# A change to a kernel

A Trainium2 kernel in Tile. Each change is traced through the code before it is run; then its result is given, and at the end why.

## The inputs

From the reference program:

~~~python
D_MODEL = 1024
BATCH = 1
SEQ = 512
DEPTH = 1
GRID_W = 64
CTX_LEN = 256
D_MIX = D_MODEL
GLA_WIDTH = D_MIX // 2
POOL_WIDTH = D_MIX - GLA_WIDTH
GLA_HEADS = 4
GLA_DV = GLA_WIDTH // GLA_HEADS
GLA_DK = GLA_DV // 2
GLA_QK = GLA_HEADS * GLA_DK
GATE_RANK = 16
GATE_NORMALIZER = 16.0
GLA_CHUNK = 64
POOL_GROUPS = 4
POOL_GC = POOL_WIDTH // POOL_GROUPS
POOL_WINDOWS = (2, 4, 8, 16)
N_EXPERTS = 32
TOP_K = 4
D_FF = D_MODEL
SWIGLU_LIMIT = 7.0
SWIGLU_ALPHA = 1.702
EXPERT_BLOCK = 128
N_MOD = 6
EPS = 1e-6
D_IN = 2 * GLA_QK + 2 * GLA_WIDTH + 2 * GATE_RANK + POOL_WIDTH
SPLIT_POINTS = (GLA_QK, 2 * GLA_QK, 2 * GLA_QK + GLA_WIDTH, 2 * GLA_QK + 2 * GLA_WIDTH,
                2 * GLA_QK + 2 * GLA_WIDTH + GATE_RANK, 2 * GLA_QK + 2 * GLA_WIDTH + 2 * GATE_RANK)
DEPTH_2 = 2
MIX_WIDTH = 2 * D_MODEL
FOURIER_WIDTH = MIX_WIDTH // 2
N_FOURIER_GROUPS = 4
FOURIER_GROUP = FOURIER_WIDTH // N_FOURIER_GROUPS
ATTN_WIDTH = MIX_WIDTH - FOURIER_WIDTH
HEAD_DIM = 128
def setup_inputs(seed=0):
    out = dict(first_inputs(seed))
    for name, value in second_inputs(seed + 1).items():
        if name != "x":
            out[name + "_2"] = value
    return out
def setup_inputs(seed=0):
    import zlib
    import numpy as np
    out = dict(_drawn_inputs(seed))
    spreads = {}
    factors = {'norm_mix_w': 4.42,
     'norm_mlp_w': 2.998,
     'gla_norm_w': 7.949,
     'b_router': 4.036,
     'b_gu': 8.0,
     'b_down': 8.0,
     'even_norm_2': 6.114,
     'q_gain_2': 8.0,
     'k_gain_2': 8.0,
     'odd_norm_2': 13.984,
     'gate_a_b_2': 64.0,
     'gate_x_b_2': 62.292,
     'final_norm_2': 7.999,
     'conv_b_2': 6.208}
    for name, (base, spread) in spreads.items():
        noise = np.random.default_rng([zlib.crc32(name.encode()), seed]).standard_normal(out[name].shape)
        drawn = base * np.exp(spread * noise) if base else spread * noise
        out[name] = __import__('jax').numpy.asarray(drawn.astype(out[name].dtype))
    for name, factor in factors.items():
        out[name] = (out[name] * factor).astype(out[name].dtype)
    return out
~~~

## The kernel

This version passes the check below. Parts that the changes do not touch are left out, as marked.

~~~python
from contextlib import ExitStack
import numpy as np
import concourse.bass as bass
import concourse.tile as tile
from concourse import mybir
from concourse._compat import with_exitstack
F32 = mybir.dt.float32
F32R = mybir.dt.float32r
BF = mybir.dt.bfloat16
I32 = mybir.dt.int32
U8 = mybir.dt.uint8
AF = mybir.ActivationFunctionType
OP = mybir.AluOpType
AX = mybir.AxisListType
PSUM = bass.MemoryType.PSUM
DRAM = bass.MemoryType.DRAM
D = 1024
T = 512
NT = 4
KT = 8
# ... lines 21 to 27 stand in the diff
K_ID, K_IOTA, K_LT, K_P, K_SLOT, K_NSLOT, K_SEL = 0, 128, 256, 384, 385, 386, 388
K_COLS = 388 + 32
def constants():
    i = np.arange(128)
    same = (i[:, None] // 64) == (i[None, :] // 64)
    s, t = i[:, None], i[None, :]
    pos = i % 64
    g = 1.0 / 16.0
    a = np.zeros((128, A_COLS), np.float32)
    le, ge = same & (s <= t), same & (s >= t)
# ... lines 38 to 63 left out
        lo = w // 2
        hi = w - 1 - lo
# ... lines 66 to 84 left out
def bcast(ap, n, off=0):
    return bass.AP(tensor=ap.tensor, offset=ap.offset + off, ap=[[0, 128], [1, n]])
class Ctx:
    pass
def setup(ctx, tc, I, C, S):
    nc = S.nc = tc.nc
    S.tc, S.I, S.C = tc, I, C
    S.const = ctx.enter_context(tc.tile_pool(name="const", bufs=1, reuse_waits="tile"))
    S.dram = ctx.enter_context(tc.tile_pool(name="scratch", bufs=1, space=DRAM))
    k = S.const.tile([128, K_COLS], F32, name="cst_k")
    nc.sync.dma_start(k, C["cst_k"])
# ... lines 96 to 102 stand in the diff
def act(S, *args, **kw):
    r = S.nc.scalar.activation(*args, **kw)
    if S.act_prev is not None:
        S.tc.add_manual_dep(r.ins, S.act_prev.name,
                            mybir.DependencyInfo(mybir.DependencyClass.NoSync, mybir.DependencyReason.DATA),
                            reason="activation order")
    S.act_prev = r.ins
# ... lines 110 to 115 left out
    S.nc.vector.tensor_tensor(lo, src, hi.bitcast(F32), op=OP.subtract)
def mm3(S, ps, lh, ll, rh, rl, start, stop):
    mm = S.nc.tensor.matmul
    mm(ps, lh, rh, start=start, stop=False)
    mm(ps, lh, rl, start=False, stop=False)
    mm(ps, ll, rh, start=False, stop=stop)
# ... lines 122 to 147 stand in the diff
        n = int(np.prod(shape[1:]))
        hi = self.ppool.tile([128, self.words], F32R, name="whi", tag="hi", bufs=self.parts)
        lo = self.ppool.tile([128, self.words], F32R, name="wlo", tag="lo", bufs=self.parts)
        hv, lv = hi[:shape[0], :n], lo[:shape[0], :n]
        if len(shape) == 3:
            hv = hv.rearrange("p (a b) -> p a b", a=shape[1])
            lv = lv.rearrange("p (a b) -> p a b", a=shape[1])
        split(S, hv, lv, rv)
        return hv, lv
# ... lines 157 to 162 left out
def phase_a(S):
    nc, tc, I, C = S.nc, S.tc, S.I, S.C
    x, cx = I["x"][0], I["ctx"][0]
    w_ada, w_in = I["w_ada"][0], I["w_in"][0]
    mm = nc.tensor.matmul
    pool = lambda c, name: c.enter_context(tc.tile_pool(name=name, bufs=1, reuse_waits="tile"))
    psum = lambda c, name: c.enter_context(tc.tile_pool(name=name, bufs=1, space=PSUM, reuse_waits="tile"))
    with ExitStack() as ax:
        W = Weights(S, ax, 1024, 4, "a_w")
        W.open_parts(ax, 2, "a_wp")
        keep = pool(ax, "a_keep")
        mt = pool(ax, "a_mt")
        big = pool(ax, "a_big")
        ca = keep.tile([128, A_COLS], F32, name="ca")
# ... lines 177 to 182 stand in the diff
        xT = [mt.tile([128, KT, T], F32R, name="xTh", tag="xTh"), big.tile([128, KT, T], F32R, name="xTl", tag="xTl")]
        mod = big.tile([128, 4, 8], F32, name="mod")
        am = big.tile([128, 16, 2], F32, name="am")
        v = big.tile([128, 6, 512], F32, name="v")
        gs = big.tile([128, NT, 4, 128], F32, name="gs")
        r_tok = big.tile([128, 6, 32], F32, name="r_tok")
        def ada_rows(n2, bank):
            p = [bank("pada0"), bank("pada1")]
            for j in range(8):
                w = W.load(w_ada[j * 128:(j + 1) * 128, n2 * 1024:(n2 + 1) * 1024], [128, 1024])
# ... lines 193 to 212 stand in the diff
            def weights(k0):
                kk = min(kn, KT - k0)
                if isinstance(c0, int):
                    return W.get(cols(c0, n, k0, kk), [128, kk, n])
                def pieces(r):
                    o, at = r[:, 0:kk * n].rearrange("p (k c) -> p k c", k=kk), 0
# ... lines 219 to 225 left out
            for k0 in range(0, KT, kn):
                wh, wl = nxt
                if k0 + kn < KT:
                    nxt = weights(k0 + kn)
                for k in range(min(kn, KT - k0)):
                    kk = k0 + k
                    for m in tiles:
                        s, o = src(m)
                        mm3(S, p[m][:, :n], s[0][:, kk, o:o + 128], s[1][:, kk, o:o + 128], wh[:, k, :], wl[:, k, :],
                            kk == 0, kk == KT - 1)
# ... lines 236 to 247 stand in the diff
                yield
        with ExitStack() as a0:
            ps = psum(a0, "a_ps")
            bank = lambda name: ps.tile([128, 512], F32, name=name, tag="bank", bufs=8)
# ... lines 252 to 255 left out
            early = pool(a0, "a_early")
# ... lines 257 to 323 left out
                    t = early.tile([128, 512], F32, name="tx", tag="tx", bufs=3)
# ... lines 325 to 330 left out
                nc.gpsimd.dma_start(wgk[32:33, :, d, :], I[bn][0:1].rearrange("r (h k) -> r h k", k=64))
            gk = big.tile([128, 6, 4, 2, 64], F32, name="gk", tag="gk")
# ... lines 333 to 346 stand in the diff
            for m0, m1 in ((0, 4), (4, 6)):
                p = bank("prT")
# ... lines 349 to 369 left out
        ps = psum(ax, "a_ps2")
        bank = lambda name: ps.tile([128, 512], F32, name=name, tag="g", bufs=4)
        fbank = lambda name: ps.tile([128, 512], F32, name=name, tag="f", bufs=4)
        late = pool(ax, "a_late")
# ... lines 374 to 411 left out
        pd = ps.tile([128, 2, 4, 2], F32, name="pd", tag="g", bufs=4)
# ... lines 413 to 420 left out
        Q2 = late.tile([128, 4, T], F32, name="Q2")
        A = late.tile([128, NT, 4, 128], F32, name="Asc")
# ... lines 423 to 476 left out
        with ExitStack() as a1:
# ... lines 478 to 480 left out
            arsum = lambda: late.tile([1, 512], F32, name="arsum", tag="ex", bufs=2)
            wp = big.tile([128, 2, 4, 128], F32R, name="wp", tag="qk")
            r = W.load(I["w_pool"][0].rearrange("g p d -> p g d"), [128, 4, 128])
            split(S, wp[:, 0], wp[:, 1], r)
            St = big.tile([128, 8, 4, 128], F32, name="St", tag="xTl")
            prev = None
            for s in range(11):
# ... lines 488 to 508 left out
                    windows(S, pl, 2 + s // 6, pp[2 + s // 6], mTp)
                if s in (7, 9):
# ... lines 511 to 517 stand in the diff
        need = [(8, 8 + n)]
        for a, b in reversed(steps[1:]):
            lo, hi = need[0]
# ... lines 521 to 529 left out
    V = pl.tile([128, 16, 64], F32, name="V0", tag="V", bufs=2)
# ... lines 531 to 534 left out
    for l, ((a, b), (lo, hi)) in enumerate(zip(steps, ranges(steps, 64))):
# ... lines 536 to 542 left out
        for (a, b), (lo, hi) in zip(steps, ranges(steps, 8)):
# ... lines 544 to 557 left out
def pool_out(S, wp, bank, g, mTp):
    nc = S.nc
    p = bank("ppo")
    mm3(S, p, wp[:, 0, g], wp[:, 1, g], mTp[:, 0, g, :], mTp[:, 1, g, :], True, True)
# ... lines 562 to 568 stand in the diff
    g1b = fin.tile([128, D], F32, name="g1b")
# ... lines 570 to 572 left out
    nc.gpsimd.dma_start(g1b, bcast(adr, D, off=0))
# ... lines 574 to 582 left out
    V = S.V
    for c, val in ((1, None), (2, 1.0)):
# ... lines 585 to 590 stand in the diff
        t = late.tile([128, 512], F32, name="tw", tag="ex", bufs=2)
# ... lines 592 to 594 left out
    get = lambda c: W.get(wout(4 + c[1], c[0]), [128, 2, 512])
    nxt = get(chunks[0])
    for h in range(2):
        cells = [fbank("pw") for _ in range(NT)]
        for k0 in (0, 2):
            wh, wl = nxt
# ... lines 601 to 632 left out
        on = late.tile([128, 4, 128], F32, name="on", tag="stt", bufs=2)
        nc.scalar.activation(on, p.rearrange("p (h e) -> p h e", h=4), AF.Square)
        ss4 = late.tile([128, 4], F32, name="ss4", tag="ss4", bufs=2)
        nc.vector.tensor_reduce(ss4, on, axis=AX.X, op=OP.add)
# ... lines 637 to 645 left out
        tk = slice(i * 128, (i + 1) * 128)
# ... lines 647 to 652 left out
    def normed(i):
        tk = slice(i * 128, (i + 1) * 128)
# ... lines 655 to 657 left out
        rs = rstd_of(S, late, ss, D, "rs1")
# ... lines 659 to 666 stand in the diff
        small = lambda n, name: fin.tile([128, n], F32, name=name, tag=name, bufs=1)
# ... lines 668 to 693 left out
        act(S, wd, lg, AF.Exp, bias=nm[:, 0:1])
# ... lines 695 to 704 left out
    on = attended(0)
    h2 = None
    for i in range(NT):
        nxt = attended(i + 1) if i + 1 < NT else None
        projected(i, on)
        on = nxt
        if i == 0:
            for n, dst in ((1, sw[:, 0]), (2, sw[:, 1])):
                nc.gpsimd.dma_start(dst, bcast(adr, D, off=n * D))
# ... lines 714 to 721 stand in the diff
    routed(NT - 1, h2)
# ... lines 723 to 726 left out
def tables(S, pl, bank, b):
# ... lines 728 to 837 stand in the diff
        nc.scalar.activation(s, g, AF.Sigmoid, scale=1.702)
        nc.vector.tensor_scalar(u, u, 7.0, -7.0, op0=OP.min, op1=OP.max)
# ... lines 840 to 889 stand in the diff
                           start=k == 0 and w is wh and a is xh, stop=False)
            for c in range(4):
# ... lines 892 to 900 stand in the diff
            nc.vector.scalar_tensor_tensor(u, u, 1.0, g, op0=OP.add, op1=OP.mult)
# ... lines 902 to 909 stand in the diff
            for k0 in range(0, KT, 2):
                wh, wl = W.get(I["w_down"][0, e, k0 * 128:(k0 + 2) * 128, :].rearrange("(k p) c -> p k c", p=128),
                               [128, 2, D])
                for k in range(2):
                    for a, w in ((ah, wh), (ah, wl), (al, wh)):
# ... lines 915 to 925 stand in the diff
            def twice(r, src=src, n=n):
# ... lines 927 to 945 stand in the diff
            if e < NE:
# ... lines 947 to 962 left out
    tk = slice(i * 128, (i + 1) * 128)
# ... lines 964 to 969 left out
def project_tm(S, W, bank, w, xT, c0, n=512):
# ... lines 971 to 973 left out
        wh, wl = W.get(w[k0 * 128:(k0 + kn) * 128, c0:c0 + n].rearrange("(k p) c -> p k c", p=128), [128, kn, n])
# ... lines 975 to 980 left out
def project_fm(S, W, bank, w, xT, c0, nt=1):
# ... lines 982 to 996 left out
    sl = pl.tile([128, T], F32R, name="sl", tag="sl", bufs=bufs)
# ... lines 998 to 1001 left out
        self.S, self.W, self.w, self.src = S, W, w, src
# ... lines 1003 to 1006 left out
        tk, cs = slice(i * 128, (i + 1) * 128), slice(h * 512, (h + 1) * 512)
        mm3(self.S, self.p[c], sh[:, tk], sl[:, tk], wh[:, cs], wl[:, cs], k == self.first, k == self.last)
    def parts(self, pl, k, tags, bufs):
        sh, sl = [pl.tile([128, T], F32R, name="s" + n, tag=t, bufs=bufs) for n, t in zip("hl", tags)]
        split(self.S, sh, sl, self.src[:, k, :])
        return sh, sl
    def run(self, pl, ks, tags=("sh", "sl"), bufs=3):
# ... lines 1014 to 1019 left out
        held = []
# ... lines 1021 to 1029 left out
    nc, I = S.nc, S.I
# ... lines 1031 to 1040 left out
    for src, dst, n in ((r2, S.v2, 112), (r3, S.v3, 80)):
# ... lines 1042 to 1062 left out
    nc.vector.tensor_scalar(S.spp, s, 8.0, None, op0=OP.mult)
def spectra_loads(S, tmp):
    nc, I, C = S.nc, S.I, S.C
# ... lines 1066 to 1078 left out
    S.gd = S.dram.tile([4, 256, 512], F32, name="gd")
# ... lines 1080 to 1094 left out
def fourier(S, W, bank, bank2, fin, ds, mix):
    nc, tc, I, C = S.nc, S.tc, S.I, S.C
    with ExitStack() as fx:
        pl = fx.enter_context(tc.tile_pool(name="f_pool", bufs=1, reuse_waits="tile"))
# ... lines 1099 to 1134 left out
    nc, I, C = S.nc, S.I, S.C
# ... lines 1136 to 1151 left out
def attention(S, W, bank, bank2, w, xT, mix, fin, ds, tabs, tpl):
    nc, tc, I, C = S.nc, S.tc, S.I, S.C
    scale = 128.0 ** -0.5
    with ExitStack() as tx:
        pl = tx.enter_context(tc.tile_pool(name="t_pool", bufs=1, reuse_waits="tile"))
# ... lines 1157 to 1248 left out
    nc, tc, I = S.nc, S.tc, S.I
# ... lines 1250 to 1273 left out
            t = [pl.tile([128, 2, 4, 128], F32R, name=f"gw{n}", tag=f"gw{n}{d}") for n in "hl"]
# ... lines 1275 to 1332 left out
def phase_c(S, out):
    nc, tc, I = S.nc, S.tc, S.I
    S.act_prev = None
    xd = S.dram.tile([T, D], F32, name="xd")
    with ExitStack() as cx:
        W = Weights(S, cx, 1024, 5, "c_w")
        pre = cx.enter_context(tc.tile_pool(name="c_pre", bufs=1, reuse_waits="tile"))
# ... lines 1340 to 1344 left out
        keep = cx.enter_context(tc.tile_pool(name="c_keep", bufs=1, reuse_waits="tile"))
        def parts(px):
            return [px.tile([128, KT, T], F32R, name="xT" + n) for n in "hl"]
        with ExitStack() as px1:
            ps = px1.enter_context(tc.tile_pool(name="c_ps", bufs=1, space=PSUM, reuse_waits="tile"))
            bank = lambda name: ps.tile([128, 512], F32, name=name, tag="pj", bufs=4)
            bank2 = lambda name: ps.tile([128, 512], F32, name=name, tag="at", bufs=4)
# ... lines 1352 to 1354 left out
            fpl = px1.enter_context(tc.tile_pool(name="c_fin", bufs=1, reuse_waits="tile"))
            fin = fpl.tile([128, 8, T], F32, name="fin")
            with ExitStack() as lx:
                xT = parts(lx.enter_context(tc.tile_pool(name="c_xT", bufs=1, reuse_waits="tile")))
                tpl = lx.enter_context(tc.tile_pool(name="c_tab", bufs=1, reuse_waits="tile"))
                with ExitStack() as nx:
                    pl = nx.enter_context(tc.tile_pool(name="c_nrm", bufs=1, reuse_waits="tile"))
# ... lines 1362 to 1396 left out
        xT = parts(xpool.enter_context(tc.tile_pool(name="c_xT2", bufs=1, reuse_waits="tile")))
        with ExitStack() as lx:
            ps = lx.enter_context(tc.tile_pool(name="c_ps2", bufs=1, space=PSUM, reuse_waits="tile"))
            pl = lx.enter_context(tc.tile_pool(name="c_op", bufs=1, reuse_waits="tile"))
# ... lines 1401 to 1429 left out
            bank2 = lambda name: ps.tile([128, 512], F32, name=name, tag="at", bufs=4)
# ... lines 1431 to 1464 left out
def tile_kernel(ctx: ExitStack, tc, I, C, out, dbg=None, stages="abc"):
    S = Ctx()
    S.dbg = dbg
    S.dbg_a = "a" in stages
    S.ctx = ctx
    S.act_prev, S.any = None, False
    setup(ctx, tc, I, C, S)
    S.v2 = S.const.tile([128, 112], F32, name="v2")
    S.v3 = S.const.tile([128, 80], F32, name="v3")
    S.spn = S.const.tile([128, 32], F32, name="spn")
    S.spp = S.const.tile([128, 32], F32, name="spp")
    with ExitStack() as rx:
        rt = rx.enter_context(tc.tile_pool(name="routing", bufs=1, side="right", reuse_waits="tile"))
        S.V = rt.tile([128, NT, NE, 6], BF, name="V")
        S.pos = rt.tile([128, NT, NE], F32, name="pos")
        S.cnt = rt.tile([128, NE], F32, name="cnt")
# ... lines 1481 to 1485 left out
        pl = ctx.enter_context(tc.tile_pool(name="dbg", bufs=1))
# ... lines 1487 to 1502 left out
    arrays, I, C = {}, {}, {}
# ... lines 1504 to 1514 left out
~~~

## The check

Each version is built for the chip and then run in the instruction-level simulator with its race detector on. The run must end, and the outputs must be finite and agree with the reference within bounds. A version can fail by a data race, a semaphore race, a deadlock, NaN or inf, wrong values, a read of memory that it has not written, or a refusal by the build. The simulator fills memory that was never written with NaN and refuses most reads of bytes that still belong to an earlier tile. Tile gives a tile its slot at its first write; tiles of one tag take their slots in the order in which the code first writes them, while other ready work may be reordered; a deadlock over slots is found when the kernel is built.

## Change 1, to the kernel above

~~~diff
--- before.py
+++ after.py
@@ -21,7 +21,7 @@
 EPS = 1e-6
 WINDOWS = (2, 4, 8, 16)
 NE = 32
-SLOTS = 128
+SLOTS = 112
 A_TF, A_TB, A_SF, A_SB = 0, 256, 512, 640
 A_MF, A_MB, A_SELX, A_SEL2, A_TOT = 768, 896, 1024, 1152, 1154
 A_COLS = 1156
@@ -96,7 +96,7 @@
     S.k = k
     S.ident = k[:, K_ID:K_ID + 128]
     S.h2d = S.dram.tile([T, D], F32, name="h2d")
-    S.ydr = S.dram.tile([640, D], F32, name="ydr")
+    S.ydr = S.dram.tile([T + SLOTS, D], F32, name="ydr")
     S.mhalf = S.const.tile([128, 8], F32, name="mhalf")
     nc.gpsimd.memset(S.mhalf, -0.5)
     S.vt1 = S.const.tile([128, 128], F32, name="vt1")
@@ -122,26 +122,27 @@
 class Weights:
     def __init__(self, S, ctx, words, raw, name):
         self.S, self.words, self.raw = S, words, raw
-        self.early = []
+        self.early, self.n = [], 0
         self.pool = ctx.enter_context(S.tc.tile_pool(name=name, bufs=1, reuse_waits="tile"))
     def open_parts(self, ctx, parts, name):
         self.parts = parts
         self.ppool = ctx.enter_context(self.S.tc.tile_pool(name=name, bufs=1, reuse_waits="tile"))
-    def load(self, view, shape):
+    def load(self, view, shape, queue=None):
         S = self.S
         n = int(np.prod(shape[1:]))
         assert n <= self.words
-        r = self.pool.tile([128, self.words], F32, name="raw", tag="raw", bufs=self.raw)
+        r = self.pool.tile([128, self.words], F32, name="raw", tag=f"raw{self.n % self.raw}")
+        self.n += 1
         rv = r[:shape[0], :n]
         if len(shape) == 3:
             rv = rv.rearrange("p (a b) -> p a b", a=shape[1])
         if callable(view):
             view(r)
         else:
-            S.nc.sync.dma_start(rv, view)
+            (queue or S.nc.sync).dma_start(rv, view)
         return rv
-    def ahead(self, views, shape):
-        self.early = [self.load(v, shape) for v in views]
+    def ahead(self, views, shape, queue=None):
+        self.early += [self.load(v, shape, queue) for v in views]
     def get(self, view, shape):
         S = self.S
         rv = self.early.pop(0) if self.early else self.load(view, shape)
@@ -177,6 +178,8 @@
         ada = keep.tile([128, 8, 32], F32, name="ada")
         rows1 = keep.tile([48, 128], F32, name="rows1")
         bro = keep.tile([8, 512], F32, name="bro")
+        one = keep.tile([128, 1], F32, name="one")
+        nc.gpsimd.memset(one, 1.0)
         adr = S.adr = S.dram.tile([4, D], F32, name="adr")
         vt = S.vt1
         mTp = mt.tile([128, 2, 4, T], F32R, name="mTp", tag="mTp")
@@ -193,20 +196,12 @@
                 q = j % 4
                 for h in range(2):
                     mm(p[h][q * 32:(q + 1) * 32, :], ada[:, j, :], w[:, h * 512:(h + 1) * 512],
-                       start=j < 4, stop=j >= 4 and (n2 < 2 or q > 0))
+                       start=j < 4, stop=j >= 4)
                 yield
-            r = []
-            for h in range(2):
-                if n2 >= 2:
-                    n = (n2 - 2) * 2 + h
-                    mm(p[h][0:32, :], S.ident[0:8, n:n + 32], bro, start=False, stop=True)
-                a = keep.tile([128, 512], F32, name="arow", tag="arow", bufs=2)
-                if h:
-                    nc.vector.tensor_copy(a, p[h])
-                else:
-                    nc.scalar.copy(a, p[h])
-                r.append(a)
-            yield r
+            a = keep.tile([128, 1024], F32, name="arow", tag="arow", bufs=1)
+            nc.scalar.copy(a[:, 0:512], p[0])
+            nc.vector.tensor_copy(a[:, 512:1024], p[1])
+            yield a[:, 0:512], a[:, 512:1024]
         def cols(c0, n, k0, kn):
             return w_in[k0 * 128:(k0 + kn) * 128, c0:c0 + n].rearrange("(k p) c -> p k c", p=128)
         def token_major(n, c0, kn, p, tiles, src, ahead=False):
@@ -236,12 +231,19 @@
                     yield
         def ada_rest(p0, p1, bank, tmp):
             for part in range(p0, p1):
-                for r in ada_rows(part, bank):
-                    if r is None:
-                        yield
+                a = keep.tile([128, 1024], F32, name="acc", tag="arow", bufs=1)
+                for j in range(8):
+                    w = W.load(w_ada[j * 128:(j + 1) * 128, part * 1024:(part + 1) * 1024], [128, 1024])
+                    if j:
+                        nc.vector.scalar_tensor_tensor(a, w, ada[:, j, 0:1], a, op0=OP.mult, op1=OP.add)
+                    else:
+                        nc.vector.tensor_scalar(a, w, ada[:, j, 0:1], None, op0=OP.mult)
+                    yield
                 for h in range(2):
+                    n = (part - 2) * 2 + h
                     p = bank("pars")
-                    mm(p[0:2, :], ca[:, A_SEL2:A_SEL2 + 2], r[h], start=True, stop=True)
+                    mm(p[0:1, :], one, a[:, h * 512:(h + 1) * 512], start=True, stop=False)
+                    mm(p[0:1, :], S.ident[0:8, n:n + 1], bro, start=False, stop=True)
                     o = tmp()
                     nc.scalar.copy(o, p[0:1, :])
                     nc.scalar.dma_start(adr[part - 2:part - 1, h * 512:(h + 1) * 512], o)
@@ -333,14 +335,15 @@
             lk = big.tile([128, 6, 4, 2, 64], F32, name="lk", tag="lk")
             qk = big.tile([128, 10, 256], F32, name="qk", tag="qk")
             q_tok, k_tok = qk[:, 0:4], qk[:, 4:10]
+            rest = ada_rest(2, 6, bank, lambda: early.tile([1, 512], F32, name="arsum", tag="tx", bufs=3))
             for _ in keys:
-                pass
+                next(rest, None)
             for m in range(6):
                 nc.vector.tensor_copy(r_tok[:, m, :], pk[m][:, 256:288])
                 nc.scalar.copy(k_tok[:, m, :], pk[m][:, 0:256])
             pq = [bank(f"pq{m}") for m in range(4)]
-            rest = ada_rest(2, 5, bank, lambda: early.tile([1, 512], F32, name="arsum", tag="tx", bufs=3))
             for _ in token_major(256, 0, 4, pq, range(4), both):
+                next(rest, None)
                 next(rest, None)
             for m in range(4):
                 nc.scalar.mul(q_tok[:, m, :], pq[m][:, 0:256], 0.125)
@@ -511,7 +514,7 @@
                     pool_out(S, wp, bank, s // 9, mTp)
             pool_out(S, wp, bank, 2, mTp)
         fin = pool(ax, "a_fin")
-        attend_out(S, ax, fin, big, late, mt, W, bank, fbank, adr, ada_rest(5, 6, fbank, arsum), wp, A, v, Q2, St, gs, mTp)
+        attend_out(S, ax, fin, big, late, mt, W, bank, fbank, adr, wp, A, v, Q2, St, gs, mTp)
 def windows(S, pl, g, pp, mTp):
     nc, C = S.nc, S.C
     def ranges(steps, n):
@@ -562,7 +565,7 @@
     sc = S.vt1[:, 40 + g:41 + g]
     nc.scalar.activation(mTp[:, 0, g, :], p, AF.Identity, scale=sc)
     nc.vector.scalar_tensor_tensor(mTp[:, 1, g, :], p, sc, mTp[:, 0, g, :].bitcast(F32), op0=OP.mult, op1=OP.subtract)
-def attend_out(S, ax, fin, big, late, mt, W, bank, fbank, adr, rest, wp, A, v, Q2, St, gs, mTp):
+def attend_out(S, ax, fin, big, late, mt, W, bank, fbank, adr, wp, A, v, Q2, St, gs, mTp):
     nc, tc, I = S.nc, S.tc, S.I
     mm = nc.tensor.matmul
     x1 = fin.tile([128, NT, D], F32, name="x1")
@@ -585,6 +588,7 @@
         for i in range(NT):
             nc.gpsimd.memset(V[:, i, :, c], 128.0 * i if val is None else val)
     nc.gpsimd.tensor_copy(V[:, :, :, 0], S.k[:, K_P:K_P + 1, None].to_broadcast([128, NT, NE]))
+    tc.keep_in_program_order(nc.gpsimd.dma_start(S.ydr[T:, :], x[0:SLOTS]))
     def wout(k0, h):
         return I["w_out"][0, k0 * 128:(k0 + 2) * 128, h * 512:(h + 1) * 512].rearrange("(k p) c -> p k c", p=128)
     def add(i, c, p):
@@ -659,8 +663,8 @@
         h2 = late.tile([128, D], F32, name="h2", tag="E")
         nc.vector.scalar_tensor_tensor(h2, x1[:, i, :], rs, sw[:, 1], op0=OP.mult, op1=OP.mult)
         nc.vector.tensor_tensor(h2, h2, sw[:, 0], op=OP.add)
-        nc.gpsimd.dma_start(S.h2d[tk, :], h2)
         nc.gpsimd.dma_start(S.ydr[tk, :], x1[:, i, :])
+        S.h2d_last = nc.gpsimd.dma_start(S.h2d[tk, :], h2).ins
         return h2
     def routed(i, h2):
         tk = slice(i * 128, (i + 1) * 128)
@@ -714,8 +718,6 @@
             nmw = late.tile([128, D], F32, name="nmw", tag="E")
             nc.scalar.dma_start(nmw, bcast(I["norm_mlp_w"], D))
             nc.vector.scalar_tensor_tensor(sw[:, 1], sw[:, 1], 1.0, nmw, op0=OP.add, op1=OP.mult)
-        for _ in range(3):
-            next(rest, None)
         if h2 is not None:
             routed(i - 1, h2)
         h2 = normed(i)
@@ -728,110 +730,107 @@
     nc = S.nc
     es = slice(b * 4, b * 4 + 4)
     oh = pl.tile([128, NT, 4, SLOTS], BF, name="oh", tag="oh", bufs=1)
-    iota = S.k[:, None, K_IOTA:K_IOTA + 128].to_broadcast([128, 4, SLOTS])
+    iota = S.k[:, None, K_IOTA:K_IOTA + SLOTS].to_broadcast([128, 4, SLOTS])
     for i in range(NT):
         nc.vector.tensor_tensor(oh[:, i], iota, S.pos[:, i, es, None].to_broadcast([128, 4, SLOTS]), op=OP.is_equal)
     p = bank("ptab")
     for e in range(4):
         for i in range(NT):
-            nc.tensor.matmul(p[:, e * 6:e * 6 + 6], oh[:, i, e, :], S.V[:, i, b * 4 + e, :], start=i == 0, stop=i == NT - 1)
-    sl = pl.tile([128, 4, 6], F32, name="sl", tag="sl", bufs=2)
-    nc.vector.tensor_copy(sl, p[:, 0:24].rearrange("p (e c) -> p e c", e=4))
-    t = pl.tile([128, 4, 4], F32, name="tsl", tag="tsl", bufs=2)
+            nc.tensor.matmul(p[:SLOTS, e * 6:e * 6 + 6], oh[:, i, e, :], S.V[:, i, b * 4 + e, :], start=i == 0, stop=i == NT - 1)
+    sl = pl.tile([SLOTS, 4, 6], F32, name="sl", tag="sl", bufs=2)
+    nc.vector.tensor_copy(sl, p[:SLOTS, 0:24].rearrange("p (e c) -> p e c", e=4))
+    t = pl.tile([SLOTS, 4, 4], F32, name="tsl", tag="tsl", bufs=2)
     tok, sct = t[:, :, 0], t[:, :, 1]
     nc.vector.tensor_tensor(tok, sl[:, :, 0], sl[:, :, 1], op=OP.add)
     nc.vector.tensor_copy(S.gi[:, es], tok)
-    nc.vector.scalar_tensor_tensor(sct, sl[:, :, 2], S.k[:, K_NSLOT:K_NSLOT + 1], tok, op0=OP.mult, op1=OP.add)
-    nc.vector.tensor_scalar(S.si[:, es], sct, S.k[:, K_SLOT:K_SLOT + 1], None, op0=OP.add)
+    nc.vector.scalar_tensor_tensor(sct, sl[:, :, 2], S.k[:SLOTS, K_NSLOT:K_NSLOT + 1], tok, op0=OP.mult, op1=OP.add)
+    nc.vector.tensor_scalar(S.si[:, es], sct, S.k[:SLOTS, K_SLOT:K_SLOT + 1], None, op0=OP.add)
     nc.vector.tensor_tensor(sct, sl[:, :, 3], sl[:, :, 4], op=OP.add)
     nc.vector.tensor_tensor(S.wt[:, es], sct, sl[:, :, 5], op=OP.add)
+def overflows(S, pl):
+    nc = S.nc
+    x = pl.tile([128, 3, NE], F32, name="ox")
+    nc.vector.tensor_scalar(x[:, 0], S.cnt, float(SLOTS), None, op0=OP.is_gt)
+    for t in (2, 3, 4):
+        nc.vector.scalar_tensor_tensor(x[:, 0], S.cnt, float(t * SLOTS), x[:, 0], op0=OP.is_gt, op1=OP.add)
+    nc.vector.memset(x[:, 1], 1.0)
+    nc.vector.tensor_tensor_scan(x[:, 2], x[:, 1], x[:, 0], 0.0, op0=OP.mult, op1=OP.add)
+    ni = pl.tile([1, 1], I32, name="oni")
+    nc.vector.tensor_copy(ni, x[0:1, 2, NE - 1:NE])
+    j1 = pl.tile([128, 1], F32, name="oj1")
+    nc.vector.memset(j1, 0.0)
+    n = nc.values_load(ni[0:1, 0:1], min_val=0, max_val=20,
+                       skip_runtime_bounds_check_because="2048 assignments, at most 512 to an expert: fewer than 20 further blocks")
+    S.over = n, x, j1
 def overflow(S, pl, ps, bank, W):
     nc, tc, I = S.nc, S.tc, S.I
     mm = nc.tensor.matmul
-    NX = 16
-    cnt = S.cnt[0:1, :]
-    x = pl.tile([1, 4, NE], F32, name="ox")
-    nc.vector.tensor_scalar(x[:, 0, :], cnt, 128.0, None, op0=OP.is_gt)
-    for t in (256.0, 384.0):
-        nc.vector.scalar_tensor_tensor(x[:, 0, :], cnt, t, x[:, 0, :], op0=OP.is_gt, op1=OP.add)
-    nc.vector.memset(x[:, 1, :], 1.0)
-    nc.vector.tensor_tensor_scan(x[:, 2, :], x[:, 1, :], x[:, 0, :], 0.0, op0=OP.mult, op1=OP.add)
-    le = pl.tile([1, 2, NX, NE], F32, name="ole")
-    j1 = S.k[0:1, K_IOTA:K_IOTA + NX]
-    nc.vector.tensor_tensor(le[:, 0], x[:, 2, None, :].to_broadcast([1, NX, NE]), j1[:, :, None].to_broadcast([1, NX, NE]),
-                            op=OP.is_lt)
-    nc.vector.tensor_tensor(le[:, 1], le[:, 0], x[:, 0, None, :].to_broadcast([1, NX, NE]), op=OP.mult)
-    r = pl.tile([1, 2, NX], F32, name="ored")
-    nc.vector.tensor_reduce(r, le, axis=AX.X, op=OP.add)
-    ei = pl.tile([1, NX + 1], I32, name="oei")
-    nc.vector.tensor_scalar(ei[:, 0:NX], r[:, 0, :], float(NE - 1), None, op0=OP.min)
-    nc.vector.tensor_copy(ei[:, NX:NX + 1], x[:, 2, NE - 1:NE])
-    base = pl.tile([1, NX], F32, name="obase")
-    nc.vector.tensor_tensor(base, j1, r[:, 1, :], op=OP.subtract)
-    nc.vector.tensor_scalar(base, base, 128.0, None, op0=OP.mult)
-    bd = S.dram.tile([1, NX], F32, name="bd")
-    pd = S.dram.tile([128, NT, NE], F32, name="pd")
-    vd = S.dram.tile([128, NT, NE, 6], BF, name="vd")
-    nc.scalar.dma_start(bd, base)
-    nc.scalar.dma_start(pd, S.pos)
-    nc.scalar.dma_start(vd, S.V)
-    n = nc.values_load(ei[0:1, NX:NX + 1], min_val=0, max_val=NX,
-                       skip_runtime_bounds_check_because="2048 assignments give fewer than 16 further blocks")
-    with tc.For_i(0, n) as j:
-        e = nc.values_load(ei[0:1, bass.ds(j, 1)], engines=[mybir.EngineType.SP], min_val=0, max_val=NE - 1,
+    n, x, j1 = S.over
+    ow = [W.ppool.tile([128, W.words], F32R, name="ow", tag=t, bufs=W.parts).bitcast(F32) for t in ("hi", "lo")]
+    with tc.If(n > 0), tc.For_i(0, n):
+        nc.vector.tensor_scalar(j1, j1, 1.0, None, op0=OP.add)
+        le = pl.tile([128, 2, NE], F32, name="ole")
+        nc.vector.tensor_scalar(le[:, 0], x[:, 2], j1, None, op0=OP.is_lt)
+        nc.vector.tensor_tensor(le[:, 1], le[:, 0], x[:, 0], op=OP.mult)
+        r = pl.tile([128, 2], F32, name="ored")
+        nc.vector.tensor_reduce(r, le, axis=AX.X, op=OP.add)
+        ei = pl.tile([128, 1], I32, name="oei")
+        nc.vector.tensor_scalar(ei, r[:, 0:1], float(NE - 1), None, op0=OP.min)
+        e = nc.values_load(ei[0:1, 0:1], engines=[mybir.EngineType.SP], min_val=0, max_val=NE - 1,
                            skip_runtime_bounds_check_because="clamped to the last expert above")
         pe = pl.tile([128, NT], F32, name="ope")
         ve = pl.tile([128, NT, 6], BF, name="ove")
         be = pl.tile([128, 1], F32, name="obe")
-        nc.sync.dma_start(be, bd[0:1, bass.ds(j, 1)].to_broadcast([128, 1]))
-        nc.sync.dma_start(pe[:, :, None], pd[:, :, bass.ds(e, 1)])
-        nc.sync.dma_start(ve[:, :, None, :], vd[:, :, bass.ds(e, 1), :])
+        nc.sync.dma_start(pe[:, :, None], S.pos[:, :, bass.ds(e, 1)])
+        nc.sync.dma_start(ve[:, :, None, :], S.V[:, :, bass.ds(e, 1), :])
+        nc.vector.tensor_tensor(be, j1, r[:, 1:2], op=OP.subtract)
+        nc.vector.tensor_scalar(be, be, float(SLOTS), None, op0=OP.mult)
         nc.vector.tensor_scalar(pe, pe, be, None, op0=OP.subtract)
         oh = pl.tile([128, NT, 4, SLOTS], BF, name="oh", tag="oh", bufs=1)
-        iota = S.k[:, None, K_IOTA:K_IOTA + 128].to_broadcast([128, NT, SLOTS])
+        iota = S.k[:, None, K_IOTA:K_IOTA + SLOTS].to_broadcast([128, NT, SLOTS])
         nc.vector.tensor_tensor(oh[:, 0], iota, pe[:, :, None].to_broadcast([128, NT, SLOTS]), op=OP.is_equal)
         p = bank("optab")
         for i in range(NT):
-            mm(p[:, 0:6], oh[:, 0, i, :], ve[:, i, :], start=i == 0, stop=i == NT - 1)
-        sl = pl.tile([128, 10], F32, name="osl")
-        oi = pl.tile([128, 2], I32, name="ooi")
-        nc.vector.tensor_copy(sl[:, 0:6], p[:, 0:6])
+            mm(p[:SLOTS, 0:6], oh[:, 0, i, :], ve[:, i, :], start=i == 0, stop=i == NT - 1)
+        sl = pl.tile([SLOTS, 10], F32, name="osl")
+        oi = pl.tile([SLOTS, 2], I32, name="ooi")
+        nc.vector.tensor_copy(sl[:, 0:6], p[:SLOTS, 0:6])
         nc.vector.tensor_tensor(sl[:, 6:7], sl[:, 0:1], sl[:, 1:2], op=OP.add)
         nc.vector.tensor_copy(oi[:, 0:1], sl[:, 6:7])
-        nc.vector.scalar_tensor_tensor(sl[:, 7:8], sl[:, 2:3], S.k[:, K_NSLOT:K_NSLOT + 1], sl[:, 6:7],
+        nc.vector.scalar_tensor_tensor(sl[:, 7:8], sl[:, 2:3], S.k[:SLOTS, K_NSLOT:K_NSLOT + 1], sl[:, 6:7],
                                        op0=OP.mult, op1=OP.add)
-        nc.vector.tensor_scalar(oi[:, 1:2], sl[:, 7:8], S.k[:, K_SLOT:K_SLOT + 1], None, op0=OP.add)
+        nc.vector.tensor_scalar(oi[:, 1:2], sl[:, 7:8], S.k[:SLOTS, K_SLOT:K_SLOT + 1], None, op0=OP.add)
         nc.vector.tensor_tensor(sl[:, 8:9], sl[:, 3:4], sl[:, 4:5], op=OP.add)
         nc.vector.tensor_tensor(sl[:, 9:10], sl[:, 8:9], sl[:, 5:6], op=OP.add)
-        xo = pl.tile([128, D], F32, name="xg", tag="xg", bufs=2)
+        xo = pl.tile([SLOTS, D], F32, name="xg", tag="xg", bufs=2)
         nc.gpsimd.indirect_dma_start(out=xo, out_offset=None, in_=S.h2d,
                                      in_offset=bass.IndirectOffsetOnAxis(ap=oi[:, 0:1], axis=0))
         def turned(src, tag):
-            t = pl.tile([128, KT, 128], F32, name="o" + tag, tag=tag, bufs=2)
+            t = pl.tile([128, KT, SLOTS], F32, name="o" + tag, tag=tag, bufs=2)
             for h in range(2):
                 p = bank("ot")
                 for k in range(4):
                     kk = h * 4 + k
-                    nc.tensor.transpose(p[:, k * 128:(k + 1) * 128], src[:, kk * 128:(kk + 1) * 128], S.ident)
-                nc.scalar.copy(t[:, h * 4:h * 4 + 4, :], p.rearrange("p (k t) -> p k t", k=4))
+                    nc.tensor.transpose(p[:, k * SLOTS:(k + 1) * SLOTS], src[:, kk * 128:(kk + 1) * 128], S.ident[:SLOTS, :SLOTS])
+                nc.scalar.copy(t[:, h * 4:h * 4 + 4, :], p[:, :4 * SLOTS].rearrange("p (k t) -> p k t", k=4))
             return t
         def weights(view, n, k):
-            w = W.ppool.tile([128, W.words], F32R, name="ow", tag=("hi", "lo")[k % 2], bufs=W.parts).bitcast(F32)[:, :n]
+            w = ow[k % 2][:, :n]
             nc.sync.dma_start(w, view.rearrange("o p c -> (o p) c"))
             return w
         def bias(view, n):
-            b = pl.tile([128, D], F32, name="ob", tag="y", bufs=2)
-            nc.sync.dma_start(b, view.to_broadcast([128, D]))
+            b = pl.tile([SLOTS, D], F32, name="ob", tag="y", bufs=2)
+            nc.sync.dma_start(b, view.to_broadcast([SLOTS, D]))
             return b
         xt = turned(xo, "xTh")
-        p = ps.tile([128, 2048], F32, name="opgu", tag="gu", bufs=1)
+        p = ps.tile([SLOTS, 2048], F32, name="opgu", tag="gu", bufs=1)
         for k in range(KT):
             w = weights(I["w_gu"][0, bass.ds(e, 1), k * 128:(k + 1) * 128, :], 2048, k)
             for c in range(4):
                 mm(p[:, c * 512:(c + 1) * 512], xt[:, k, :], w[:, c * 512:(c + 1) * 512], start=k == 0, stop=k == KT - 1)
-        g = pl.tile([128, D], F32, name="g", tag="g", bufs=1)
-        u = pl.tile([128, D], F32, name="u", tag="u", bufs=1)
-        s = pl.tile([128, D], F32, name="s", tag="s", bufs=1)
+        g = pl.tile([SLOTS, D], F32, name="g", tag="g", bufs=1)
+        u = pl.tile([SLOTS, D], F32, name="u", tag="u", bufs=1)
+        s = pl.tile([SLOTS, D], F32, name="s", tag="s", bufs=1)
         nc.vector.tensor_tensor(g, p[:, 0:D], bias(I["b_gu"][0, bass.ds(e, 1), 0:D], 0), op=OP.add)
         nc.vector.tensor_tensor(u, p[:, D:2 * D], bias(I["b_gu"][0, bass.ds(e, 1), D:2 * D], 1), op=OP.add)
         nc.vector.tensor_scalar(g, g, 7.0, None, op0=OP.min)
@@ -840,50 +839,62 @@
         nc.vector.scalar_tensor_tensor(u, u, 1.0, g, op0=OP.add, op1=OP.mult)
         nc.vector.tensor_tensor(u, u, s, op=OP.mult)
         at = turned(u, "xTl")
-        p = ps.tile([128, D], F32, name="opd", tag="dn", bufs=1)
+        p = ps.tile([SLOTS, D], F32, name="opd", tag="dn", bufs=1)
         for k in range(KT):
             w = weights(I["w_down"][0, bass.ds(e, 1), k * 128:(k + 1) * 128, :], D, k)
             for c in range(2):
                 mm(p[:, c * 512:(c + 1) * 512], at[:, k, :], w[:, c * 512:(c + 1) * 512], start=k == 0, stop=k == KT - 1)
         nc.vector.tensor_tensor(g, p, bias(I["b_down"][0, bass.ds(e, 1), :], 2), op=OP.add)
-        nc.vector.scalar_tensor_tensor(g, g, sl[:, 9:10], S.g2b, op0=OP.mult, op1=OP.mult)
+        nc.vector.scalar_tensor_tensor(g, g, sl[:, 9:10], S.g2b[:SLOTS], op0=OP.mult, op1=OP.mult)
         nc.gpsimd.indirect_dma_start(out=S.ydr, out_offset=bass.IndirectOffsetOnAxis(ap=oi[:, 1:2], axis=0),
                                      in_=g, in_offset=None, compute_op=OP.add)
 def phase_b(S):
     nc, tc, I = S.nc, S.tc, S.I
     mm = nc.tensor.matmul
     with ExitStack() as bx:
+        bt = bx.enter_context(tc.tile_pool(name="b_bias", bufs=1, reuse_waits="tile")).tile([64, 3072], F32R, name="bt")
         W = Weights(S, bx, 2048, 9, "b_w")
         W.open_parts(bx, 3, "b_wp")
         pl = bx.enter_context(tc.tile_pool(name="b_pool", bufs=1, reuse_waits="tile"))
         ps = bx.enter_context(tc.tile_pool(name="b_ps", bufs=1, space=PSUM, reuse_waits="tile"))
         def bank(name):
             return ps.tile([128, 512], F32, name=name, tag="tr", bufs=2)
-        S.gi = pl.tile([128, NE], I32, name="gi")
-        S.si = pl.tile([128, NE], I32, name="si")
-        S.wt = pl.tile([128, NE], F32, name="wt")
+        S.gi = pl.tile([SLOTS, NE], I32, name="gi")
+        S.si = pl.tile([SLOTS, NE], I32, name="si")
+        S.wt = pl.tile([SLOTS, NE], F32, name="wt")
         S.g2b = pl.tile([128, D], F32, name="g2b")
-        nc.scalar.dma_start(S.g2b, bcast(S.adr, D, off=3 * D))
         xg, xT, aT, ac = {}, {}, {}, {}
-        def gather(e):
-            xg[e] = pl.tile([128, D], F32, name="xg", tag="xg", bufs=2)
+        def gather(e, gi=None):
+            xg[e] = pl.tile([SLOTS, D], F32, name="xg", tag="xg", bufs=2)
+            gi = S.gi[:, e:e + 1] if gi is None else gi
             nc.gpsimd.indirect_dma_start(out=xg[e], out_offset=None, in_=S.h2d,
-                                         in_offset=bass.IndirectOffsetOnAxis(ap=S.gi[:, e:e + 1], axis=0))
+                                         in_offset=bass.IndirectOffsetOnAxis(ap=gi, axis=0))
+        def first_tokens():
+            oh = pl.tile([128, NT, SLOTS], BF, name="oh0", tag="s", bufs=1)
+            p = bank("ptok")
+            for i in range(NT):
+                nc.vector.tensor_scalar(oh[:, i], S.k[:, K_IOTA:K_IOTA + SLOTS], S.pos[:, i, 0:1], None, op0=OP.is_equal)
+                mm(p[:SLOTS, 0:2], oh[:, i], S.V[:, i, 0, 0:2], start=i == 0, stop=i == NT - 1)
+            t = pl.tile([SLOTS, 2], F32, name="tk0")
+            nc.vector.tensor_copy(t, p[:SLOTS, 0:2])
+            gi = pl.tile([SLOTS, 1], I32, name="gi0")
+            nc.vector.tensor_tensor(gi, t[:, 0:1], t[:, 1:2], op=OP.add)
+            return gi
         def turn(src, dst, e, name, bufs):
-            dst[e] = [pl.tile([128, KT, 128], F32R, name=name + n, tag=name + n, bufs=bufs) for n in "hl"]
+            dst[e] = [pl.tile([128, KT, SLOTS], F32R, name=name + n, tag=name + n, bufs=bufs) for n in "hl"]
             for h in range(2):
                 p = bank("p" + name)
                 for k in range(4):
                     kk = h * 4 + k
-                    nc.tensor.transpose(p[:, k * 128:(k + 1) * 128], src[:, kk * 128:(kk + 1) * 128], S.ident)
+                    nc.tensor.transpose(p[:, k * SLOTS:(k + 1) * SLOTS], src[:, kk * 128:(kk + 1) * 128], S.ident[:SLOTS, :SLOTS])
                 split(S, dst[e][0][:, h * 4:h * 4 + 4, :], dst[e][1][:, h * 4:h * 4 + 4, :],
-                      p.rearrange("p (k t) -> p k t", k=4))
+                      p[:, :4 * SLOTS].rearrange("p (k t) -> p k t", k=4))
         def gate_up(e):
-            p = ps.tile([128, 2048], F32, name="pgu", tag="gu", bufs=1)
-            lhs = sel[:, e:e + 1].to_broadcast([64, 128])
+            p = ps.tile([SLOTS, 2048], F32, name="pgu", tag="gu", bufs=1)
+            lhs = sel[:, e:e + 1].to_broadcast([64, SLOTS])
             xh, xl = xT.pop(e)
             for k in range(KT):
-                wh, wl = W.get(I["w_gu"][0, e, k * 128:(k + 1) * 128, :], [128, 2048])
+                wh, wl = held.pop(0) if held else W.get(I["w_gu"][0, e, k * 128:(k + 1) * 128, :], [128, 2048])
                 for a, w in ((xh, wh), (xh, wl), (xl, wh)):
                     for c in range(4):
                         mm(p[:, c * 512:(c + 1) * 512], a[:, k, :], w[:, c * 512:(c + 1) * 512],
@@ -892,9 +903,9 @@
                 mm(p[:, c * 512:(c + 1) * 512], lhs, bt[:, c * 512:(c + 1) * 512], start=False, stop=True)
             return p
         def swiglu(e, p):
-            g = pl.tile([128, D], F32, name="g", tag="g", bufs=1)
-            u = pl.tile([128, D], F32, name="u", tag="u", bufs=1)
-            s = pl.tile([128, D], F32, name="s", tag="s", bufs=1)
+            g = pl.tile([SLOTS, D], F32, name="g", tag="g", bufs=1)
+            u = pl.tile([SLOTS, D], F32, name="u", tag="u", bufs=1)
+            s = pl.tile([SLOTS, D], F32, name="s", tag="s", bufs=1)
             nc.vector.tensor_scalar(g, p[:, 0:D], 7.0, None, op0=OP.min)
             nc.scalar.activation(s, g, AF.Sigmoid, scale=1.702)
             nc.vector.tensor_scalar(u, p[:, D:2 * D], 7.0, -7.0, op0=OP.min, op1=OP.max)
@@ -902,8 +913,8 @@
             nc.vector.tensor_tensor(u, u, s, op=OP.mult)
             return u
         def down(e):
-            p = ps.tile([128, D], F32, name="pd", tag="dn", bufs=1)
-            lhs = sel[:, e:e + 1].to_broadcast([64, 128])
+            p = ps.tile([SLOTS, D], F32, name="pd", tag="dn", bufs=1)
+            lhs = sel[:, e:e + 1].to_broadcast([64, SLOTS])
             for c in range(2):
                 mm(p[:, c * 512:(c + 1) * 512], lhs, bt[:, 2048 + c * 512:2048 + (c + 1) * 512], start=True, stop=False)
             ah, al = aT.pop(e)
@@ -915,11 +926,10 @@
                         for c in range(2):
                             mm(p[:, c * 512:(c + 1) * 512], a[:, k0 + k, :], w[:, k, c * 512:(c + 1) * 512],
                                start=False, stop=k0 + k == KT - 1 and a is al)
-            y = pl.tile([128, D], F32, name="y", tag="y", bufs=2)
-            nc.vector.scalar_tensor_tensor(y, p, S.wt[:, e:e + 1], S.g2b, op0=OP.mult, op1=OP.mult)
+            y = pl.tile([SLOTS, D], F32, name="y", tag="y", bufs=2)
+            nc.vector.scalar_tensor_tensor(y, p, S.wt[:, e:e + 1], S.g2b[:SLOTS], op0=OP.mult, op1=OP.mult)
             nc.gpsimd.indirect_dma_start(out=S.ydr, out_offset=bass.IndirectOffsetOnAxis(ap=S.si[:, e:e + 1], axis=0),
                                          in_=y, in_offset=None, compute_op=OP.add)
-        bt = pl.tile([64, 3072], F32R, name="bt")
         sel = pl.tile([64, NE], F32R, name="sel")
         raws = []
         for src, c, n in ((I["b_gu"], 0, 2048), (I["b_down"], 2048, 1024)):
@@ -927,19 +937,20 @@
                 nc.sync.dma_start(r[0:32, :n], src[0])
                 nc.sync.dma_start(r[32:64, :n], src[0])
             raws.append((W.load(twice, [64, n]), c, n))
-        W.ahead([I["w_gu"][0, 0, k * 128:(k + 1) * 128, :] for k in range(W.raw - 2)], [128, 2048])
-        z = pl.tile([128, D], F32, name="zero", tag="y", bufs=2)
-        nc.gpsimd.memset(z, 0.0)
-        nc.gpsimd.dma_start(S.ydr[T:, :], z)
+        ahead = [I["w_gu"][0, 0, k * 128:(k + 1) * 128, :] for k in range(W.raw - 2)]
+        W.ahead(ahead[:4], [128, 2048])
+        with tc.issue_after(S.h2d_last):
+            W.ahead(ahead[4:], [128, 2048], nc.gpsimd)
+        for r, c, n in raws:
+            nc.scalar.copy(bt[:, c:c + n], r)
+            nc.vector.tensor_tensor(bt[32:64, c:c + n], r[32:64], bt[32:64, c:c + n].bitcast(F32), op=OP.subtract)
+        nc.vector.tensor_copy(sel, S.k[0:64, K_SEL:K_SEL + 32])
+        gather(0, first_tokens())
+        nc.sync.dma_start(S.g2b, bcast(S.adr, D, off=3 * D))
+        overflows(S, pl)
+        overflow(S, pl, ps, bank, W)
+        held = [W.get(I["w_gu"][0, 0, 0:128, :], [128, 2048])]
         tables(S, pl, bank, 0)
-        gather(0)
-        nc.vector.tensor_copy(sel, S.k[0:64, K_SEL:K_SEL + 32])
-        for r, c, n in raws:
-            hi = W.ppool.tile([128, W.words], F32R, name="bhi", tag="hi", bufs=W.parts)
-            nc.scalar.copy(bt[0:32, c:c + n], r[0:32])
-            nc.scalar.copy(hi[32:64, :n], r[32:64])
-            nc.vector.tensor_tensor(bt[32:64, c:c + n], r[32:64], hi[32:64, :n].bitcast(F32), op=OP.subtract)
-        overflow(S, pl, ps, bank, W)
         gather(1)
         turn(xg.pop(0), xT, 0, "xT", 2)
         for e in range(NE + 1):
~~~

### Trace

1. Hunks, in order.
 - SLOTS 128→112; `S.ydr` 640→624 rows.
 - `Weights`: raw tag `raw{n % raw}`, a queue argument, `early +=`.
 - Phase A: `one` [128,1]; one `arow` [128,1024] with bufs=1; `ada_rest` accumulates on VectorE, covers parts 2..5 and starts before `keys`.
 - `attend_out`: `rest` dropped; `x[0:SLOTS]` fills `ydr[T:]`; h2d and ydr stores swapped, `S.h2d_last` kept.
 - `tables`: 112 rows.
 - `overflows`/`overflow`: per-partition block arithmetic, `tc.If` plus loop, pos and V read from SBUF, `ow` hoisted.
 - Phase B: `bt` in its own pool, `first_tokens`, 112-row tiles, overflow before `tables(0)`, `held`.

2. Scatter bounds. The index is V's third column times `K_NSLOT`, plus tok, plus `K_SLOT`. The 640 rows of the old code were 512 + 128, which fits K_SLOT = 512 + p. An empty slot p = 111 then gives 623, the last row of 624. A filled slot gives tok ≤ 511. The constants' values are left out, but a base above 512 would have overrun 640 at p = 127. In bounds.

3. Raw rotation, phase B. Does a fixed tag block a load? The `raws` take raw0 and raw1, `ahead` takes raw2..raw8, nine in all. `held` pops expert 0's k=0 (raw2); `gate_up(0)` pops k=1..6 (raw3..raw8); k=7 is load 9, raw0, whose readers are the `bt` copies traced earlier. Each later `get` splits its tile at once, so load n+9 waits only on an earlier split. Closed for phase B. In phase A the printed loads are read directly after the load (`mm`, `split`, `scalar_tensor_tensor`), so rotation over four holds. Phase C's load sites are partly left out; a raw tile held across five later loads would block there, and no printed line shows one.

4. `ada_rest` arithmetic. Old row 0 was the sum over j of `ada[:, j, 0]`ᵀw, partials in rows 0, 32, 64 and 96, plus bro row n (column 0 of `S.ident[0:8, n:n+32]`), and `p[0:1]` was stored. New: `a` = Σ_j w_j · ada[:, j, 0], first j by `tensor_scalar`, so nothing unwritten is read; `one`ᵀa sums 128 partitions, and `S.ident[0:8, n:n+1]` adds bro row n. For part 5, h=1, n = 3·2+1 = 7, inside eight rows. The first matmul has start=True and the second start=False on the same partition and columns, so it accumulates as the Trainium skill's PSUM page states for `has_written`. Values agree.

5. Slots in phase A. `arow` has one buffer: `acc` of part 3 is first written after part 2's two `one` matmuls, all traced earlier. `ada_rows` formerly used both `arow` buffers per call, so single occupancy per call is the same. Banks: the `for _ in keys` loop takes at most 8 steps, and the first `pars` comes at the ninth `next`. That is after the pk copies, with pq holding four of eight. The rest total 36 steps, up to 24 consumed in print; the drain stands in the left-out lines. The old count was 27 with 8 consumed, leaving 19; now 12 to 20 remain, depending on how much of `keys` was already run. All adr rows are written before `attend_out` provided that drain is complete.

6. The `ydr[T:]` fill. Shapes: `x[0:112]` is [112, 1024], and `ydr[512:624]` likewise. The contents are finite and those rows are only dummy targets. The name `x` in `attend_out` and the builder's `keep_in_program_order` are not defined in print; their definitions are left out. Scatters are ordered after both writes by tracking of the DRAM tile.

7. Overflow arithmetic. `j1` was iota; its name and `is_lt` suggest values 1,2,.... Now memset 0 then +1, so the first trip has 1. With counts [230, 100, 120, ...], x0 = [2,0,1], the scan is [2,2,3]. Trip 1: none < 1, e=0, base 112. Trip 2: e=0, base 224. Trip 3: the scan values 2,2 < 3, e=2, base (3−2)·112 = 112. Correct. A count of 512 passes 112, 224, 336 and 448: four further blocks, covering five. Most blocks: eighteen experts at 113 give 18 (4·4+2 is also 18), below 20.

8. Does `S.cnt` hold data on all 128 partitions? It is a [128, NE] tile whose writer is left out; ranks in `pos` need the running count on every partition. Had only row 0 been written, the instructions that fill `x` would read memory that was not written. The printed shape favours a full write, but this stays a residual.

9. SBUF to SBUF DMAs. `S.pos[:, :, bass.ds(e, 1)]` keeps partitions in dim 0 and moves only in the free dimension; the Trainium skill's DMA page makes dim 0 alone carry partitions, which holds. There is no cast, F32→F32 and BF→BF.

10. Hoisted `ow`. Each of the two tiles is rewritten for even or odd k; k=2's DMA has a write-after-read dependency on k=0's matmuls, tracked by Tile. One of three `hi`/`lo` buffers each, freed after the loop, then `held` takes one. No circle.

11. Tags around overflow. `xg` has two buffers: expert 0's gather holds one, `xo` the second, and `gather(1)` follows `xo`'s last reader. `oh0` in tag `s` is read by `ptok` matmuls before any `s`. `sel`, `bt` and `g2b` are written before use; `held` is bound before `gate_up` is called. Two scatter-adds to `ydr` may touch the same token, and Tile orders them through the DRAM tile.

12. `bt` split. `nc.scalar.copy(bt[:, c:c+n], r)` rounds 64 rows; then rows 32..63 become r minus rounded, in place, both inputs starting at partition 32. Same quadrant. Columns 0..2047 and 2048..3071 cover 3072.

13. Shapes. Transposes: src [112,128], identity [112,112], output [128,112], 4·112 = 448 ≤ 512 columns. `p[:SLOTS, ...]` against 112-row tiles match; `S.g2b[:SLOTS]` matches. PSUM tags remain 2+4+2 = 8 banks. SBUF: phase B shrinks overall (`ole` 4096→256 bytes, transposed tiles 4096→3584), `bt` only moves.

14. `issue_after(S.h2d_last)`: three gpsimd loads follow an instruction that depends on none of them, so no cycle; `gather(0)` comes later on the same queue.

15. Forecast: no printed line carries a fault. The riskiest new access is `overflow` running early with `x`, `j1` and `S.cnt` on all partitions; for `j1` it closes by `nc.vector.memset(j1, 0.0)` followed by the +1, matching the one-based blocks. Residual doubt lies in left-out lines: phase C's held raws, the drain of `rest`, and the name `x`. A pass is expected.

Verdict before the run: it passes the check (chance of passing: 72 in 100).

### Result

The version passed the check.

## Why change 1 passed

A near version deadlocked:

~~~text
DeadlockException: Deadlock detected!
Tile ow_2852 (needed by I-2787, BassTileLoopBlock from kernel.py::767) is waiting for a slot of tag 'hi' of pool 'b_wp' (bufs=3); only 1 of that tag's slots is held (by whi_2783), but this control-flow block can't start until as many are free as its body uses.
Tile raw_3276 (needed by I-3277, InstDMACopy from kernel.py::141) is waiting for a slot of tag 'raw' (without tag= or offset=, a tile's tag is its name) of pool 'b_w' (bufs=9); all of that tag's slots are held by raw_2691, raw_2693, raw_2695, raw_2697, raw_2699, raw_2701, raw_3096, raw_3240, raw_3258.
[cut]
~~~

From that version to this one (the hunks that bear on the fault; 14 others are left out):

~~~diff
--- before.py
+++ after.py
@@ -765,5 +767,6 @@
     mm = nc.tensor.matmul
     n, x, j1 = S.over
-    with tc.For_i(0, n):
+    ow = [W.ppool.tile([128, W.words], F32R, name="ow", tag=t, bufs=W.parts).bitcast(F32) for t in ("hi", "lo")]
+    with tc.If(n > 0), tc.For_i(0, n):
         nc.vector.tensor_scalar(j1, j1, 1.0, None, op0=OP.add)
         le = pl.tile([128, 2, NE], F32, name="ole")
@@ -813,5 +816,5 @@
             return t
         def weights(view, n, k):
-            w = W.ppool.tile([128, W.words], F32R, name="ow", tag=("hi", "lo")[k % 2], bufs=W.parts).bitcast(F32)[:, :n]
+            w = ow[k % 2][:, :n]
             nc.sync.dma_start(w, view.rearrange("o p c -> (o p) c"))
             return w
@@ -935,20 +938,18 @@
                 nc.sync.dma_start(r[32:64, :n], src[0])
             raws.append((W.load(twice, [64, n]), c, n))
-        W.ahead([I["w_gu"][0, 0, k * 128:(k + 1) * 128, :] for k in range(W.raw - 2)], [128, 2048])
-        z = pl.tile([128, D], F32, name="zero", tag="y", bufs=2)
-        nc.gpsimd.memset(z, 0.0)
-        nc.gpsimd.dma_start(S.ydr[T:, :], z)
+        ahead = [I["w_gu"][0, 0, k * 128:(k + 1) * 128, :] for k in range(W.raw - 2)]
+        W.ahead(ahead[:4], [128, 2048])
+        with tc.issue_after(S.h2d_last):
+            W.ahead(ahead[4:], [128, 2048], nc.gpsimd)
+        for r, c, n in raws:
+            nc.scalar.copy(bt[:, c:c + n], r)
+            nc.vector.tensor_tensor(bt[32:64, c:c + n], r[32:64], bt[32:64, c:c + n].bitcast(F32), op=OP.subtract)
+        nc.vector.tensor_copy(sel, S.k[0:64, K_SEL:K_SEL + 32])
         gather(0, first_tokens())
         nc.sync.dma_start(S.g2b, bcast(S.adr, D, off=3 * D))
         overflows(S, pl)
+        overflow(S, pl, ps, bank, W)
+        held = [W.get(I["w_gu"][0, 0, 0:128, :], [128, 2048])]
         tables(S, pl, bank, 0)
-        nc.vector.tensor_copy(sel, S.k[0:64, K_SEL:K_SEL + 32])
-        for r, c, n in raws:
-            hi = W.ppool.tile([128, W.words], F32R, name="bhi", tag="hi", bufs=W.parts)
-            nc.scalar.copy(bt[0:32, c:c + n], r[0:32])
-            nc.scalar.copy(hi[32:64, :n], r[32:64])
-            nc.vector.tensor_tensor(bt[32:64, c:c + n], r[32:64], hi[32:64, :n].bitcast(F32), op=OP.subtract)
-        held = [W.get(I["w_gu"][0, 0, k * 128:(k + 1) * 128, :], [128, 2048]) for k in range(1)]
-        overflow(S, pl, ps, bank, W)
         gather(1)
         turn(xg.pop(0), xT, 0, "xT", 2)
~~~

The easiest place to break was the slot supply of tags `hi` and `lo` (`bufs=W.parts`, three) around the overflow loop. The near version ran `held = [W.get(...)]` before `overflow(...)`, and `weights` allocated its tiles inside the loop body, one per `k` and alternating by `("hi", "lo")[k % 2]`. Each of the two `KT` loops therefore drew four from each tag.

The message gives the deciding rule: a control-flow block cannot start until as many slots are free as its body uses for tiles first written in it. `whi_2783` held one of three. Its last readers are the matmuls of `gate_up(0)`, written after the loop and kept behind it because `pgu` follows the body's `opgu` in tag `gu`, so the block could not start. The jam of nine `raw` tiles is likely a consequence: six fit expert 0's loads for k=1 to 6, and three came later.

Here `ow = [W.ppool.tile(...) ... for t in ("hi", "lo")]` stands before `tc.If(n > 0), tc.For_i(0, n)`. The body uses `w = ow[k % 2][:, :n]` and rewrites the same two tiles. Their first write is still in the body, so it needs one slot of each tag instead of a new tile for each `weights` call. `held` also follows `overflow`, so no weight part waits across the block. Either edit alone is likely enough (not run). The kernel before the change allocated in the body too. Its only earlier `hi` users were the `bhi` tiles, whose readers precede the loop.

On a chip. No chip run of this version is shown, and a pass in the simulator leaves that open.

The trace in hindsight. The forecast was right. Step 10 decided it: one `ow` per tag, then `held` after the loop, "No circle". It did not state the rule that a block must find free all the slots that its body uses for tiles first written in it, so it closed the risk only in part; step 15 ranked `S.cnt` and `j1` above it. Recounted: 36 steps of `ada_rest` (four parts of nine), 24 at most consumed in print, load 9 falling on `raw0`, at most 18 further blocks, 448 transpose columns, 8 PSUM banks. Steps 2, 3, 5, 6 and 8 rested partly on left-out lines. The pass settles, for the checker, that the name `x` resolves, that the drain of `rest` and phase C's raw rotation hold, and that the slot indices stay within 624 rows.

To carry over. When tiles are first written inside a Tile loop or If body, count the slots per tag that the body needs and check that no tile of that tag, held for a reader after the block, leaves too few free.
